# A change to a kernel

A Trainium2 kernel in raw Bass. Each change is traced through the code before it is run; then its result is given, and at the end why.

## The inputs

From the reference program:

~~~python
D_MODEL = 1024
BATCH = 1
SEQ = 256
DEPTH = 2
N_A = DEPTH // 2
N_B = DEPTH - N_A
N_DENSE = (DEPTH + 1) // 2
N_MOE = DEPTH // 2
GLA_HEADS = 4
GLA_DK = D_MODEL // 2 // GLA_HEADS
GLA_DV = D_MODEL // GLA_HEADS
GLA_QK = GLA_HEADS * GLA_DK
GLA_V = GLA_HEADS * GLA_DV
GLA_GATE_RANK = 16
GLA_GATE_NORM = 16.0
GLA_CHUNK = 64
GLA_IN = 2 * GLA_QK + GLA_V + GLA_GATE_RANK + GLA_V
SB_HEADS = 8
SB_HEAD_DIM = D_MODEL // SB_HEADS
SB_BLOCK = 128
FFN_DIM = 2816
N_EXPERTS = 8
TOP_K = 2
EXPERT_DIM = 3584
RMS_EPS = 1e-6
DEPTH_2 = 1
HEAD_DIM = 64
A_HEADS = D_MODEL // 128
B_HEADS = D_MODEL // 256
C_HEADS = D_MODEL // 256
A_DIM = A_HEADS * HEAD_DIM
B_DIM = B_HEADS * HEAD_DIM
C_DIM = C_HEADS * HEAD_DIM
D_MIX = A_DIM + B_DIM + C_DIM
IN_SPLITS = (A_DIM, A_DIM, A_DIM, A_HEADS, 2 * B_DIM, B_DIM, B_HEADS, B_HEADS, B_DIM, C_DIM, C_DIM, C_DIM, C_DIM)
IN_WIDTH = 3 * A_DIM + A_HEADS + 4 * B_DIM + 2 * B_HEADS + 4 * C_DIM
Q_BLOCK = 128
MLSTM_CHUNK = 64
EPS = 1e-6
def setup_inputs(seed=0):
    out = dict(first_inputs(seed))
    for name, value in second_inputs(seed + 1).items():
        if name != "x":
            out[name + "_2"] = value
    return out
def setup_inputs(seed=0):
    import zlib
    import numpy as np
    out = dict(_drawn_inputs(seed))
    spreads = {}
    factors = {'norm_mix_g_2': 2.69,
     'a_q_g_2': 4.95,
     'a_k_g_2': 6.463,
     'out_g_2': 3.938,
     'norm_ffn_g_2': 4.613,
     'ffn_conv_b_2': 4.601}
    for name, (base, spread) in spreads.items():
        noise = np.random.default_rng([zlib.crc32(name.encode()), seed]).standard_normal(out[name].shape)
        drawn = base * np.exp(spread * noise) if base else spread * noise
        out[name] = __import__('jax').numpy.asarray(drawn.astype(out[name].dtype))
    for name, factor in factors.items():
        out[name] = (out[name] * factor).astype(out[name].dtype)
    return out
~~~

## The kernel

This version passes the check below. Parts that the changes do not touch are left out, as marked.

~~~python
def build(nc, IN, out):
    import concourse.bass as bass
    from concourse import mybir
    from contextlib import ExitStack
    F32, F32R, I32 = mybir.dt.float32, mybir.dt.float32r, mybir.dt.int32
    ACT, ALU, AX = mybir.ActivationFunctionType, mybir.AluOpType, mybir.AxisListType
    P = 128
    _, S, D = IN["x"].shape
    TT = S // P
    KD = D // P
    EPS = 1e-6
    NEG = -1e30
    F1 = IN["ffn_w_gate"].shape[2]
    F2 = IN["w_down_2"].shape[1]
    _, NE, _, FE = IN["moe_w_gate"].shape
# ... lines 16 to 25 left out
    EJ = 512
    NEJ = FE // EJ
# ... lines 28 to 41 left out
    with ctx:
        def sb(name, shape, dt=F32):
            return ctx.enter_context(nc.sbuf_tensor(name, shape, dt))
        sems = {}
        def sg(name):
            if name not in sems:
                sems[name] = ctx.enter_context(nc.semaphore(name))
            return sems[name]
# ... lines 50 to 84 left out
        bank = [ctx.enter_context(nc.psum_tensor(f"bank{b}", [P, 512], F32)) for b in range(8)]
        ar_at = [0]
        def ar_reset(at=0):
# ... lines 88 to 95 left out
        at = [0, 0, 0]
# ... lines 97 to 238 left out
        def see(eng, label):
            b, n = turns[label]
            eng.wait_ge(full[b], n + 1)
            return bank[b]
# ... lines 243 to 338 left out
        class Hi(Split):
            def one(self, i):
# ... lines 341 to 346 left out
                nc.scalar.activation(wh[:, i % NW, :], raw[:, i % NR, :], ACT.Copy).then_inc(hi_ready[ph], 1)
# ... lines 348 to 355 left out
        for j in range(NEJ):
# ... lines 357 to 359 left out
        uorder += [("d", NEJ - 1, 0), ("d", NEJ - 1, 1)]
        UC = len(uorder)
# ... lines 362 to 427 left out
        xg = ar(KD * P).rearrange("p (k s) -> p k s", k=KD)
        xgh, xgl = xTh[:, :, 0:P], xTl[:, :, 0:P]
# ... lines 430 to 480 left out
        def _(sp):
# ... lines 482 to 490 left out
            def load_expert(c, e):
                kind, j, k = uorder[c % UC]
                ee = e + c // UC
                to, arrived = moe_raw(c)
                if kind == "d":
# ... lines 496 to 498 left out
                else:
                    src = IN["moe_w_gate" if kind == "g" else "moe_w_up"][0, bass.ds(ee, 1), k * (D // 2):(k + 1) * (D // 2),
# ... lines 501 to 682 left out
        def _(act):
# ... lines 684 to 686 left out
            def split_x(blocks, src=xT, written=None, to=xTh):
                for i, (lab, ix) in enumerate(blocks):
# ... lines 689 to 692 left out
                    A(V.activation(to[ix], src[ix], ACT.Copy), "xh_ready")
# ... lines 694 to 719 left out
            def query(b):
                A(V.activation(g["Q"][:, b * 512:(b + 1) * 512], see(act, ("q", b))[:, :], ACT.Copy, scale=GDK ** -0.5),
                  frees=("q", b))
                hi.upto(pos["q", b] + NW)
            def key(b):
                A(V.activation(g["K"][:, b * 512:(b + 1) * 512], see(act, ("k", b))[:, :], ACT.Copy), frees=("k", b))
# ... lines 726 to 738 left out
            def value(c, t):
                A(V.activation(gv[:, t, c * 512:(c + 1) * 512], see(act, ("v", c, t))[:, :], ACT.Copy), frees=("v", c, t))
# ... lines 741 to 752 left out
            value(0, 0)
            value(0, 1)
            value(1, 0)
            for t in range(TT):
                squares(t, 0)
            value(1, 1)
# ... lines 759 to 769 left out
            def ffn(f, conv):
                for j in range(NJ1):
# ... lines 772 to 781 left out
                        last_tap(0, gp)
                        hi.upto(min(pos[f, j, "g"] + NW, len(pieces) - 1))
                        gone(act, (f, j, "g"))
                        A(V.activation(f_sg[:, j % 2, :], f_cu[:, j % 2, 0:512], ACT.Silu), "silu_" + f)
                        last_tap(1, see(act, (f, j, "u")))
                    else:
                        if j >= 2:
                            act.wait_ge(sg("act_" + f), j - 1)
                        A(V.activation(f_sg[:, j % 2, :], gp[:, :], ACT.Silu), frees=(f, j, "g"))
                    hi.upto(min(pos[f, j, "g"] + NW, len(pieces) - 1))
                    act.wait_ge(sg("act_" + f), j + 1)
                    A(V.activation(acth[:, j % 2, :], f_act[:, j % 2, :], ACT.Copy), "acth_" + f)
                hi.upto(min(pos[f, NJ1 - 1, "d"] + NW - 1, len(pieces) - 1))
            split_x(quarters("n1"))
            hi.upto(pos[("wo", 1), 1] + NW)
            ffn("f1", False)
            norm(lambda t: [("f1", "acc", t, 0), ("f1", "acc", t, 1)])
            split_x(quarters("n2"), written="kv_x")
            hi.upto(pos["sk", 1])
            def value(c, t):
                A(V.activation(sv[:, t, c * 512:(c + 1) * 512], see(act, ("sv", c, t))[:, :], ACT.Copy), frees=("sv", c, t))
            for t in range(TT):
                value(0, t)
            hi.upto(pos[("sv", 0), 1] + NW)
            for b in range(4):
                A(V.activation(skT[:, 2 * b:2 * b + 2, :].rearrange("p h s -> p (h s)"), see(act, ("sk", b))[:, :], ACT.Copy),
                  frees=("sk", b))
                hi.upto(pos["sk", b] + NW)
            for t in range(TT):
                value(1, t)
                split_x(quarters("n2")[2 * t:2 * t + 2], xq)
            hi.upto(pos["sq", 3])
            def decays(hp):
                h2 = slice(2 * hp, 2 * hp + 2)
                for hd in (2 * hp, 2 * hp + 1):
                    A(V.activation(sE[:, hd, :], see(act, ("z", hd))[:, 0:384], ACT.Abs))
                A(V.activation(sE[:, h2, :], sE[:, h2, :], ACT.Exp, scale=-1.0))
            def logs(hp):
                h2 = slice(2 * hp, 2 * hp + 2)
                A(V.activation(sE[:, h2, :], sE[:, h2, :], ACT.Ln, bias=c_one), "sb_ln")
            for b in range(4):
                A(V.activation(sqT[:, 2 * b:2 * b + 2, :].rearrange("p h s -> p (h s)"), see(act, ("sq", b))[:, :],
                               ACT.Copy, scale=float(P) ** -0.5), frees=("sq", b))
                if b < 3:
                    hi.upto(pos["sq", b] + NW)
                if b:
                    decays(b - 1)
                if b == 2:
                    for hp in range(2):
                        logs(hp)
            decays(3)
            for hp in range(2, 4):
                logs(hp)
            for hd in range(SH):
                A(V.activation(sU[:, hd, :], see(act, ("stay", hd))[:, 0:384], ACT.Exp), frees=("stay", hd))
            split_x(head_pairs)
            hi.upto(pos["sq", 3] + NW)
            def moe_hi(at, c):
                s = (M0 + c) % NW
                src, arrived = moe_raw(c)
                act.wait_ge(arrived, at(16 * (PC // NRX), 16 * (c // NRX + 1)))
                if c >= NW:
                    act.wait_ge(sg("moe_used"), at(PC, c - NW + 1))
                V.activation(wh[:, s, :], src, ACT.Copy).then_inc(sg("hi_moe"), 1)
            def at_first(a, b):
                return b
            for c in range(2):
                released(act, N_PRE - NW + c)
                moe_hi(at_first, c)
            norm(lambda t: [("swo", 0, t), ("swo", 1, t)])
            for c in range(2, NW):
                released(act, N_PRE - NW + c)
                moe_hi(at_first, c)
            act.wait_ge(sg("rt_max"), 1)
# ... lines 856 to 866 stand in the diff
                        n = NEJ * i + j
                        act.wait_ge(sg("moe_Tfull"), at(2 * NEJ, n + 1))
                        V.activation(eactTh[:, 4 * (n % 2):4 * (n % 2) + 4, :], bank[4][:, :].rearrange("p (k s) -> p k s", k=4),
                                     ACT.Copy).then_inc(sg("moe_actTh"), 1)
                    for q, (kind, j, k) in enumerate(uorder):
                        c = UC * i + q
                        if kind == "g" and k == 1:
                            n = NEJ * i + j
                            act.wait_ge(sg("moe_used"), at(PC, c + 1))
                            act.wait_ge(sg("moe_act"), at(2 * NEJ, n + 1))
                            V.activation(esg[:, n % 2, :], bank[n % 2][:, :], ACT.Silu).then_inc(sg("moe_silu"), 1)
                        tail = (kind, j, k) == ("d", NEJ - 2, 1)
                        if kind == "g" and k == 1 and j >= 1:
                            actT_hi(j - 1)
                        if (kind, j, k) == ("d", NEJ - 2, 0):
                            actT_hi(NEJ - 1)
                        if kind == "d" and j == NEJ - 1:
                            if k == 0:
                                act.wait_ge(sg("moe_yfull"), at(2, i + 1))
                            else:
                                act.wait_ge(sg("moe_used"), at(PC, UC * (i + 1)))
# ... lines 888 to 893 stand in the diff
                            hi.upto(N_PRE + c + NW - PC)
                        if (kind, j, k) == ("g", 4, 1):
# ... lines 896 to 902 stand in the diff
                A(V.activation(junk, h[:, t, :], ACT.Square, accum_out=ssq[:, 2 * t:2 * t + 1]), "ssq_ready")
                act.wait_ge(sg("hg"), t + 1)
                A(V.activation(junk, xn[:, t, :], ACT.Square, accum_out=ssq[:, 2 * t + 1:2 * t + 2]), "ssq_ready")
            split_x(quarters("n4"))
            for c0, n, to in ((C_AV, AD, b_av), (C_BV, BD, b_bv), (C_BO, BD, b_bo), (C_CI, BD, b_ci), (C_CG, BD, b_cg)):
                act.dma_start(to, IN["b_in_2"][0:1, c0:c0 + n].to_broadcast([P, n])).then_inc(sg("tmb_in"), 16)
            hi.upto(pos["ak", 0])
            act.wait_ge(sg("c_pre"), 1)
            A(V.activation(m["Q"], m["Q"], ACT.Silu))
            A(V.activation(m["K"], m["E"], ACT.Sigmoid, scale=-1.0), "c_sig")
            A(V.activation(m["qt"], m["W"], ACT.Exp, scale=-1.0))
            A(V.activation(lbp, lbp, ACT.Exp), "c_lb")
            A(V.activation(m["qt"], m["qt"], ACT.Ln, bias=c_one), "c_ln")
            hi.upto(pos["ak", 1])
            act.wait_ge(sg("c_ls"), 1)
            A(V.activation(m["W"], m["W"], ACT.Exp), "c_exp")
            act.wait_ge(sg("c_mixd"), 1)
            A(V.activation(m["W"], m["W"], ACT.Ln), "c_ln2")
            act.wait_ge(sg("hl_A"), 1)
            def ahead(i):
                for nm in hl_pieces.get(i - 1, []):
                    if nm in pos:
                        hi.upto(pos[nm] + NW)
                if i == 4:
                    act.wait_ge(sg("row_abs"), 1)
                    A(V.activation(cS[0:72, :], cS[0:72, :], ACT.Exp, scale=-1.0))
                    A(V.activation(mS[0:72, :], mS[0:72, :], ACT.Exp, scale=-1.0))
            exps("hl", m, ahead)
            hi.upto(pos[("av",), 1] + NW)
            act.wait_ge(sg("aqk"), 1)
            A(V.activation(rs[:, 0:4 * S], aq.rearrange("p b s -> p (b s)"), ACT.Square))
            A(V.activation(rs[:, 4 * S:8 * S], ak.rearrange("p b s -> p (b s)"), ACT.Square), "qk_sq")
            A(V.activation(cS[0:72, :], cS[0:72, :], ACT.Ln, bias=c_one[0:72, :]))
            A(V.activation(mS[0:72, :], mS[0:72, :], ACT.Ln, bias=c_one[0:72, :]), "row_ln")
            for i in range(4):
                A(V.activation(rs[:, i * 512:(i + 1) * 512], see(act, ("qkss", i))[:, :], ACT.Ln, scale=1.0 / HD, bias=c_eps),
                  frees=("qkss", i))
            for i in range(2):
                A(V.activation(rs[:, i * 4 * S:(i + 1) * 4 * S], rs[:, i * 4 * S:(i + 1) * 4 * S], ACT.Exp, scale=-0.5), "qk_rstd")
            A(V.activation(cg[:, :, :], cg[:, :, :], ACT.Silu))
            for t in range(TT):
                gone(act, ("bvo", t))
            A(V.activation(bog[:, :, :], bog[:, :, :], ACT.Sigmoid), "gates")
            def probs(hd):
                act.wait_ge(sg("s_max"), hd + 1)
                for t in range(TT):
                    sl = sS[:, hd % 3, 0:P] if t == 0 else sS[:, hd % 3, P:3 * P]
                    k = hd * TT + t
                    A(V.activation(sl, sl, ACT.Exp, bias=nmx[:, k:k + 1], accum_out=asum[:, k:k + 1]), "s_exp")
            probs(0)
            for hd in range(AH):
                if hd + 1 < AH:
                    probs(hd + 1)
                if hd == 2:
                    hi.upto(pos[("w2", 1), 1])
                A(V.activation(pTs[:, hd % 2, :], see(act, ("pT", hd))[:, 0:384], ACT.Copy), frees=("pT", hd))
            act.wait_ge(sg("b_pre"), 12)
            A(V.activation(bc[:, :, :], bc[:, :, :], ACT.Silu), "b_act")
            act.wait_ge(sg("o_fox"), 1)
            A(V.activation(osq[:, 0:TT * AD].rearrange("p (t n) -> p t n", t=TT), o_all[:, :, 0:AD], ACT.Square))
            A(V.activation(osq[:, TT * AD:TT * (AD + BD)].rearrange("p (t n) -> p t n", t=TT), o_all[:, :, AD + BD:D], ACT.Square),
              "o_sq")
            mt = see(act, "mT")[:, :].rearrange("p (a t r) -> p a t r", a=2, t=TT)
            A(V.activation(em.rearrange("p (t h) -> p t h", t=TT), mt[:, 0, :, 0:BH], ACT.Exp, scale=-1.0))
            A(V.activation(iT.rearrange("p (t h) -> p t h", t=TT), mt[:, 1, :, 0:BH], ACT.Copy), frees="mT")
            for hd in range(BH):
                gone(act, ("P2", hd))
                for st in range(TT):
                    sl = Dm[:, hd % 2, 0:S] if st == 0 else Dm[:, hd % 2, S:384]
                    A(V.activation(sl, sl, ACT.Exp, bias=iT[:, st * BH + hd:st * BH + hd + 1]), "d_exp")
            split_x(quarters("yy", True)[0:2])
            act.wait_ge(sg("o_lstm"), 1)
            A(V.activation(osq[:, TT * (AD + BD):TT * D].rearrange("p (t n) -> p t n", t=TT), o_all[:, :, AD:AD + BD], ACT.Square),
              "o_sq")
# ... lines 977 to 983 left out
        def _(dve):
# ... lines 985 to 1258 left out
            C(V.tensor_tensor(cmp1, cmp1, cmp2, ALU.add))
            C(V.tensor_reduce(rank, cmp1, AX.X, ALU.add))
            C(V.tensor_scalar(selx, rank, 1.5, None, ALU.is_lt), "rt_sel")
            C(V.tensor_reduce(mx, lg, AX.X, ALU.max))
            C(V.tensor_tensor(ex, lg, bcast(mx, [P, TT, NE]), ALU.subtract), "rt_max")
            pp = see(dve, "pos")[:, 0:TT * NE].rearrange("p (t e) -> p t e", t=TT)
            C(V.scalar_tensor_tensor(lg, pp, 1.0, selx, ALU.add, ALU.mult), frees="pos")
            for k in range(2):
                C(V.tensor_scalar(pm[:, k * NE:(k + 1) * NE, :], lg.rearrange("p t e -> p e t"), -1.0 - P * k, None, ALU.add))
            iota2 = iota[:, :].unsqueeze(1).to_broadcast([P, TT, P])
            def onehot(u, value):
                pmu = pm[:, bass.ds(u, 1), :].rearrange("p a t -> p (a t)")
                V.tensor_tensor(oh, iota2, pmu.unsqueeze(2).to_broadcast([P, TT, P]), ALU.is_equal).then_inc(sg("moe_oh"), 1)
                dve.wait_ge(sg("moe_oh"), value)
            def gates_now(u):
                V.tensor_copy(gnow, gt[:, bass.ds(u, 1), :].rearrange("p a t -> p (a t)")).then_inc(sg("moe_gates"), 1)
            def gather_out(half, b, value):
                dve.wait_ge(sg("moe_xgfull"), value)
                V.tensor_tensor(xg[:, 4 * half:4 * half + 4, :], b[:, :].rearrange("p (k s) -> p k s", k=4),
                                cols("ffn_norm", KD + 4 * half, 4).unsqueeze(2).to_broadcast([P, 4, P]),
                                ALU.mult).then_inc(sg("moe_xg"), 1)
            def xg_lo(half, value):
                hs = slice(4 * half, 4 * half + 4)
                dve.wait_ge(sg("moe_xh"), value)
                V.tensor_tensor(xgl[:, hs, :], xg[:, hs, :], xgh[:, hs, :].bitcast(F32), ALU.subtract).then_inc(sg("moe_xl"), 1)
            onehot(0, 1)
            C(V.tensor_reduce(cmax[0:1, 0:1], see(dve, "cnt")[0:1, 0:NE], AX.X, ALU.max), frees="cnt")
            C(V.tensor_scalar(cmax[0:1, 1:2], cmax[0:1, 0:1], P + 0.5, float(NPAIR), ALU.is_gt, ALU.mult))
            C(V.tensor_copy(more_i[0:1, 0:1], cmax[0:1, 1:2]), "more_ready")
            tick("moe_act")
            tick("moe_act")
            tick("moe_h")
            for half in range(2):
                gather_out(half, bank[7 if half == 0 else 0], half + 1)
            for half in range(2):
                xg_lo(half, half + 1)
            dve.wait_ge(sg("rt_exp"), 1)
            C(V.tensor_tensor(ex, ex, selx, ALU.mult))
            C(V.tensor_reduce(exs, ex, AX.X, ALU.add))
            C(V.reciprocal(exs, exs))
            for k in range(2):
                C(V.tensor_tensor(gt[:, k * NE:(k + 1) * NE, :], ex.rearrange("p t e -> p e t"),
                                  exs.unsqueeze(1).to_broadcast([P, NE, TT]), ALU.mult))
            gates_now(0)
            for c in range(2, NW):
                moe_lo_one(at_first, c)
            def experts(at, more_follow):
                for i in range(2):
                    def actT_lo(j):
                        n = NEJ * i + j
                        ks = slice(4 * (n % 2), 4 * (n % 2) + 4)
                        dve.wait_ge(sg("moe_actTh"), at(2 * NEJ, n + 1))
                        V.tensor_tensor(eactTl[:, ks, :], bank[4][:, :].rearrange("p (k s) -> p k s", k=4),
                                        eactTh[:, ks, :].bitcast(F32), ALU.subtract).then_inc(sg("moe_actTl"), 1)
                    def weights_lo(q):
                        if UC * i + q + NW < PC or more_follow:
                            moe_lo_one(at, UC * i + q + NW)
                    for q, (kind, j, k) in enumerate(uorder[:-2]):
                        if kind == "g" and k == 1 and j >= 1:
                            actT_lo(j - 1)
                        if (kind, j, k) == ("d", NEJ - 2, 0):
                            actT_lo(NEJ - 1)
                        if kind == "u" and k == 1:
                            n = NEJ * i + j
                            dve.wait_ge(sg("moe_used"), at(PC, UC * i + q + 1))
                            dve.wait_ge(sg("moe_silu"), at(2 * NEJ, n + 1))
                            V.tensor_tensor(eact[:, n % 2, :], esg[:, n % 2, :], bank[2 + n % 2][:, :],
                                            ALU.mult).then_inc(sg("moe_act"), 1)
                        weights_lo(q)
                        if not more_follow and UC * i + q + NW >= PC:
                            lo.upto(N_PRE + UC * i + q + NW - PC)
                        if kind == "u" and k == 1 and j == 4:
                            dve.wait_ge(sg("moe_ohfull"), at(2, i + 1))
                            V.tensor_copy(ghot, bank[7][:, S:S + 1]).then_inc(sg("moe_ghot"), 1)
# ... lines 1333 to 1347 stand in the diff
                        hs = h[:, t, half * 512:(half + 1) * 512]
                        V.tensor_tensor(hs, hs, bank[(7, 4, 5, 6)[q]][:, :], ALU.add).then_inc(sg("moe_h"), 1)
                    weights_lo(UC - 2)
                    weights_lo(UC - 1)
            more = pairs(dve, experts)
            dve.wait_ge(sg("fg_in"), 16)
            for t in range(TT):
                dve.wait_ge(sg("moe_h"), more * 8 + (8 * NPAIR + 1 - (TT - 1 - t)))
                C(V.tensor_tensor(xn[:, t, :], h[:, t, :], fgain, ALU.mult), "hg")
            def both_means(t):
                a, b = slice(2 * t, 2 * t + 1), slice(2 * t + 1, 2 * t + 2)
                dve.wait_ge(sg("ssq_ready"), ssqs[0] + 2 * (t + 1))
                C(V.tensor_scalar(ms[:, a], ssq[:, a], 1.0 / D, EPS, ALU.mult, ALU.add))
                C(V.tensor_scalar(ms[:, b], ssq[:, b], 1.0 / D, None, ALU.mult))
                C(V.scalar_tensor_tensor(ms[:, b], ms[:, a], EPS, ms[:, b], ALU.mult, ALU.add), "ms_ready")
            def scale_both(t):
                root()
                C(V.tensor_scalar(xn[:, t, :], xn[:, t, :], rstd[:, 2 * t + 1:2 * t + 2], None, ALU.mult), "xn_ready")
            both_means(0)
            scale_both(0)
            both_means(1)
            ssqs[0] += 2 * TT
            tile_first("n4", [(xT, "norm_mix_g_2", 0)], lambda: scale_both(1))
            for t in range(TT):
                C(V.scalar_tensor_tensor(h[:, t, :], h[:, t, :], rstd[:, 2 * t:2 * t + 1], fgain, ALU.mult, ALU.mult))
            lo.upto(N_PRE + NW - 1)
            dve.wait_ge(sg("mix_zero"), 1)
            def fm_bias(dst, lab, nm, r0):
                C(V.tensor_tensor(dst, see(dve, lab)[:, :].rearrange("p (e s) -> p e s", e=2),
                                  bcast(cols(nm, r0, 2), [P, 2, S]), ALU.add), frees=lab)
            q3 = m["Q"].rearrange("p (e s) -> p e s", e=2)
            f3 = m["E"].rearrange("p (e s) -> p e s", e=2)
            fm_bias(q3, ("cqf", 0), "cqf_b", 0)
            lo.upto(pos["aq", 1])
            fm_bias(f3, ("cqf", 1), "cqf_b", 2)
            lbl = cols("lb_logits_2", 0, 2)
            C(V.tensor_tensor(lbp, lbl, lbl, ALU.subtract))
            C(V.scalar_tensor_tensor(m["W"], m["E"], -1.0, m["E"], ALU.mult, ALU.max), "c_pre")
            dve.wait_ge(sg("c_lb"), 1)
            C(V.reciprocal(lb1, lbp))
            C(V.tensor_tensor(lbp, lbp, lb1, ALU.mult))
            C(V.tensor_tensor(lbp, lbp, lbp, ALU.subtract))
            C(V.tensor_scalar(lbp, lbp, 0.0, None, ALU.max))
            C(V.tensor_scalar(lb1, lbp, -1.0, 1.0, ALU.mult, ALU.add))
            dve.wait_ge(sg("c_ln"), 1)
            C(V.scalar_tensor_tensor(m["A"], m["E"], 0.0, m["qt"], ALU.min, ALU.subtract))
            C(V.tensor_scalar(m["W"], m["A"], -1.0, 80.0, ALU.mult, ALU.min), "c_ls")
            C(V.memset(m["E"], 0.0))
            C(V.memset(m["qt"], 0.0))
            dve.wait_ge(sg("c_exp"), 1)
            for b in range(2):
                bs = slice(b * S, (b + 1) * S)
                C(V.tensor_scalar(m["W"][:, bs], m["W"][:, bs], lbp[:, b:b + 1], lb1[:, b:b + 1], ALU.mult, ALU.add))
                C(V.tensor_scalar(m["K"][:, bs], m["K"][:, bs], lb1[:, b:b + 1], None, ALU.mult))
            tick("c_mixd")
            dve.wait_ge(sg("c_ln2"), 1)
            C(V.tensor_tensor(m["A"], m["A"], m["W"], ALU.add), "hl_A")
            rw = slice(0, 72)
            dve.wait_ge(sg("tmb_in"), 16 * 5)
            for t in range(TT):
                ps = see(dve, ("cig", t))
                C(V.tensor_tensor(ci[:, t, :], ps[:, 0:BD], b_ci, ALU.add), "ci")
                C(V.tensor_tensor(cg[:, t, :], ps[:, BD:2 * BD], b_cg, ALU.add), frees=("cig", t))
            def projections(i):
                for nm in hl_pieces.get(i, []):
                    if nm == "rows":
                        for lab in ("cf", "bi", "bf"):
                            see(dve, lab)
                        C(V.memset(xT[:, 0:5, :], 0.0))
                        for lab, dst, k in (("cf", ncS, 0), ("bi", iF, 1), ("bf", nM, 2)):
                            C(V.tensor_scalar(dst[rw, :], see(dve, lab)[rw, 0:S], vT[rw, 0, R_G + 2 + k:R_G + 3 + k], None, ALU.add),
                              frees=lab)
                        C(V.scalar_tensor_tensor(cS[rw, :], ncS[rw, :], -1.0, ncS[rw, :], ALU.mult, ALU.max))
                        C(V.scalar_tensor_tensor(mS[rw, :], nM[rw, :], -1.0, nM[rw, :], ALU.mult, ALU.max), "row_abs")
# ... lines 1422 to 1529 left out
        def _(pe):
            T = nc.tensor
            def take(label):
# ... lines 1533 to 1535 left out
                return bank[b]
# ... lines 1537 to 1595 left out
            def out_proj(nm, between={}):
                def part(c, t, half):
                    lab, i = (nm, c, t), pos[(nm, c), half]
                    ps = take(lab) if half == 0 else bank[turns[lab][0]]
# ... lines 1600 to 1732 left out
            def ffn(f):
                def down(j):
# ... lines 1735 to 1738 left out
                    for t in range(TT):
                        for half in range(2):
                            lab = (f, "acc", t, half)
                            ps = take(lab) if j == 0 else bank[turns[lab][0]]
# ... lines 1743 to 1768 left out
                gone(pe, ("sk", hd // 2))
                gone(pe, ("sq", hd // 2))
                ps = take(("z", hd))
                T.matmul(ps[:, 0:S], skT[:, hd, 0:P], sqT[:, hd, :], start=True, stop=True)
                done(T.matmul(ps[:, S:384], skT[:, hd, P:S], sqT[:, hd, P:S], start=True, stop=True), ("z", hd))
            def sums(hd):
                pe.wait_ge(sg("sb_keep"), hd + 1)
                ps = take(("stay", hd))
                T.matmul(ps[:, 0:384], ident[:, :], sU[:, hd, :], start=True, stop=False)
                T.matmul(ps[:, 0:P], nafter[:, :], sT[:, hd, 0:P], start=False, stop=False)
                T.matmul(ps[:, P:S], nafter[:, :], sT[:, hd, P:S], start=False, stop=False)
                T.matmul(ps[:, P:S], nones, sT[:, hd, S:384], start=False, stop=False)
                done(T.matmul(ps[:, S:384], nafter[:, :], sT[:, hd, S:384], start=False, stop=True), ("stay", hd))
            for b in range(4):
                fm(("sq", b), b == 0)
                if b:
                    for hd in (2 * b - 2, 2 * b - 1):
                        scores(hd)
            pe.wait_ge(sg("masks2"), 1)
            pe.wait_ge(sg("nones"), 1)
            sums(0)
            for hd in (SH - 2, SH - 1):
                scores(hd)
            for hd in range(1, SH):
                sums(hd)
            for c in range(2):
                for t in range(TT):
                    gone(pe, ("sv", c, t))
            for hp in range(SH // 2):
                ps = take(("so", hp))
                for i in range(2):
                    hd = 2 * hp + i
                    pe.wait_ge(sg("sb_wm"), hd + 1)
                    vs = slice(hd * P, (hd + 1) * P)
                    T.matmul(ps[:, i * S:i * S + P], sv[:, 0, vs], sU[:, hd, 0:P], start=True, stop=True)
                    T.matmul(ps[:, i * S + P:(i + 1) * S], sv[:, 0, vs], sU[:, hd, P:S], start=True, stop=False)
                    ins = T.matmul(ps[:, i * S + P:(i + 1) * S], sv[:, 1, vs], sU[:, hd, S:384], start=False, stop=True)
                done(ins, ("so", hp))
            out_proj("swo")
            norm("n3")
            pe.wait_ge(sg("rt_in"), 16)
            ps = take("lg")
            for t in range(TT):
                x_done("n3", [t])
                for k in range(KD):
                    ins = T.matmul(ps[:, t * NE:(t + 1) * NE], xT[:, k, t * P:(t + 1) * P], wrt[:, k, :],
                                   start=(k == 0), stop=(k == KD - 1))
            done(ins, "lg")
            pe.wait_ge(sg("rt_sel"), 1)
            ps = take("pos")
            T.matmul(ps[:, 0:NE], before3[:, 0, :], selx[:, 0, :], start=True, stop=True)
            T.matmul(ps[:, NE:2 * NE], before3[:, 1, :], selx[:, 0, :], start=True, stop=False)
            done(T.matmul(ps[:, NE:2 * NE], before3[:, 0, :], selx[:, 1, :], start=False, stop=True), "pos")
            ps = take("cnt")
            T.matmul(ps[:, 0:NE], before3[:, 1, :], selx[:, 0, :], start=True, stop=False)
            done(T.matmul(ps[:, 0:NE], before3[:, 1, :], selx[:, 1, :], start=False, stop=True), "cnt")
            for b in range(8):
                pe.wait_ge(freed[b], uses_before_moe[b])
            def gather(half, b):
                for k in range(4):
                    kk = 4 * half + k
                    for t in range(TT):
                        ins = T.matmul(b[:, k * P:(k + 1) * P], xn[:, t, kk * P:(kk + 1) * P], oh[:, t, :],
                                       start=(t == 0), stop=(t == TT - 1))
                ins.then_inc(sg("moe_xgfull"), 1)
            pe.wait_ge(sg("moe_oh"), 1)
            gather(0, bank[7])
            gather(1, bank[0])
            def used(ins):
                ins.then_inc(sg("moe_used"), 1)
            def experts(at, more_follow):
                def here(c, k):
                    moe_split(pe, at, c)
                    return of(wh, M0 + c, k), of(wl, M0 + c, k)
# ... lines 1843 to 1848 stand in the diff
                                ins = mm3(b[:, :], xgh[:, kk, :], xgl[:, kk, :], h_[:, k, :], l_[:, k, :], kk == 0, kk == KD - 1)
                            used(ins)
                    def transposed(j):
                        n = NEJ * i + j
                        pe.wait_ge(sg("moe_act"), at(2 * NEJ, n + 3))
                        for k in range(4):
                            ins = T.transpose(bank[4][:, k * P:(k + 1) * P], eact[:, n % 2, k * P:(k + 1) * P], ident[:, :])
                        ins.then_inc(sg("moe_Tfull"), 1)
                    def down(j, between=None):
                        n = NEJ * i + j
                        pe.wait_ge(sg("moe_actTl"), at(2 * NEJ, n + 1))
                        for part in range(2):
                            if part and between is not None:
                                between()
                            h_, l_ = here(UC * i + upos["d", j, part], 2)
                            for k in range(2):
                                kk = 4 * (n % 2) + 2 * part + k
                                for half in range(2):
                                    hs = slice(half * 512, (half + 1) * 512)
                                    ins = mm3(bank[5 + half][:, :], eactTh[:, kk, :], eactTl[:, kk, :], h_[:, k, hs], l_[:, k, hs],
                                              j == 0 and part == 0 and k == 0, False)
                            used(ins)
                    def last_down():
                        n = NEJ * i + NEJ - 1
                        pe.wait_ge(sg("moe_actTl"), at(2 * NEJ, n + 1))
                        for half in range(2):
                            hs = slice(half * 512, (half + 1) * 512)
                            for part in range(2):
                                h_, l_ = here(UC * i + upos["d", NEJ - 1, part], 2)
                                for k in range(2):
                                    kk = 4 * (n % 2) + 2 * part + k
                                    ins = mm3(bank[5 + half][:, :], eactTh[:, kk, :], eactTl[:, kk, :], h_[:, k, hs], l_[:, k, hs],
                                              False, part == 1 and k == 1)
                                if half:
                                    used(ins)
                            if half == 0:
                                ins.then_inc(sg("moe_yfull"), 1)
                    def scatter(t, half, b):
                        hs = slice(half * 512, (half + 1) * 512)
# ... lines 1888 to 1894 stand in the diff
                        gate_up(bank[n % 2], "g", j)
                        if j == 1:
                            pe.wait_ge(sg("moe_h"), at(8, 4 * i + 1))
                        if j:
                            transposed(j - 1)
                        gate_up(bank[2 + n % 2], "u", j)
                        if j == NEJ - 1:
                            down(j - 1, lambda: transposed(NEJ - 1))
                        elif j:
                            down(j - 1)
                        if j == 3:
                            pe.wait_ge(sg("moe_gates"), at(2, i + 1))
                            for t in range(TT):
                                T.transpose(bank[7][:, t * P:(t + 1) * P], oh[:, t, :], ident[:, :])
                            for t in range(TT):
                                ins = T.matmul(bank[7][:, S:S + 1], oh[:, t, :], gnow[:, t:t + 1], start=(t == 0), stop=(t == TT - 1))
                            ins.then_inc(sg("moe_ohfull"), 1)
# ... lines 1912 to 1923 stand in the diff
            pe.wait_ge(sg("more_ready"), 1)
            for pair in range(NPAIR - 2):
                experts(lambda a, b: pair * a + b, True)
            more = pe.value_load(more_i[0:1, 0:1], min_val=0, max_val=NPAIR)
            with pe.Fori(0, more + 1) as again:
                experts(lambda a, b: again * a + ((NPAIR - 2) * a + b), True)
            experts(lambda a, b: more * a + ((NPAIR - 1) * a + b), False)
            pe.wait_ge(sg("moe_h"), more * 8 + (8 * NPAIR + 1))
            norm("n4")
            x_first()
            tm(("cig",), [0])
            x_rest()
            tm(("cig",), [1])
            for b in range(2):
                fm(("cqf", b))
            def rows():
                pe.wait_ge(sg("ws_in"), 96)
                for i, nm in enumerate(("cf", "bi", "bf")):
                    ps = take(nm)
                    for k in range(KD):
                        ins = T.matmul(ps[0:72, 0:S], ws[:, k, WS0[i]:WS0[i] + 72], xT[:, k, :], start=(k == 0), stop=(k == KD - 1))
                    done(ins, nm)
            def project(i):
                for nm in hl_pieces.get(i, []):
                    if nm == "rows":
                        rows()
                    elif nm[0] == "av":
                        tm(("av",), [nm[1]])
                    else:
                        fm(nm)
            levels("hl", m, False, project, lambda: pe.wait_ge(sg("hl_A"), 1))
            tm(("bvo",), [0])
            pe.wait_ge(sg("qk_sq"), 1)
            for i in range(4):
                done(T.matmul(take(("qkss", i))[:, :], pair64[:, :], rs[:, i * 512:(i + 1) * 512], start=True, stop=True),
                     ("qkss", i))
            tm(("bvo",), [1])
            pe.wait_ge(sg("ci"), TT)
            for t in range(TT):
                ps = take(("co", t))
                for hd in range(CH):
                    b, hf = hd // 2, hd % 2
                    o = ps[:, hd * HD:(hd + 1) * HD]
                    cs = slice(hd * HD, (hd + 1) * HD)
                    if t:
                        T.matmul(o, m["crs"][:, hf * 256 + b * P:hf * 256 + (b + 1) * P], ci[:, 0, cs], start=True, stop=False)
                    ins = T.matmul(o, m["att"][:, hf, (2 * t + b) * P:(2 * t + b + 1) * P], ci[:, t, cs], start=(t == 0), stop=True)
                done(ins, ("co", t))
            pe.wait_ge(sg("qk_n"), 2)
            pe.wait_ge(sg("c_rows"), 1)
            ao = [take(("ao", t)) for t in range(TT)]
            def fox_scores(hd):
                b, r = hd // 2, slice(64 * (hd % 2), 64 * (hd % 2) + 64)
                ps = take(("s", hd))
                for t in range(TT):
                    o, ks = (ps[:, 0:P], slice(0, P)) if t == 0 else (ps[:, P:3 * P], slice(0, S))
                    T.matmul(o, aq[r, b, t * P:(t + 1) * P], ak[r, b, ks], start=True, stop=False)
                    ins = T.matmul(o, sel[r, hd, :], ncS[r, ks], start=False, stop=True)
                done(ins, ("s", hd))
            def fox_values(hd):
                gone(pe, ("pT", hd))
                cs = slice(hd * HD, (hd + 1) * HD)
                i0 = T.matmul(ao[0][:, cs], pTs[:, hd % 2, 0:P], av[:, 0, cs], start=True, stop=True)
                T.matmul(ao[1][:, cs], pTs[:, hd % 2, P:S], av[:, 0, cs], start=True, stop=False)
                i1 = T.matmul(ao[1][:, cs], pTs[:, hd % 2, S:384], av[:, 1, cs], start=False, stop=True)
                if hd == AH - 1:
                    done(i0, ("ao", 0))
                    done(i1, ("ao", 1))
            def fox_transposes(hd):
                ps = take(("pT", hd))
                pe.wait_ge(sg("s_exp"), TT * (hd + 1))
                for i in range(3):
                    ins = T.transpose(ps[:, i * P:(i + 1) * P], sS[:, hd % 3, i * P:(i + 1) * P], ident[:, :])
# ... lines 1997 to 2050 left out
def kernel(**inputs):
# ... lines 2052 to 2057 left out
    for name, a in inputs.items():
        a = np.ascontiguousarray(a)
        arrays[f"in_{name}"] = a
        aps[name] = nc.dram_tensor(f"in_{name}", a.shape, mybir.dt.from_np(a.dtype), kind="ExternalInput").ap()
    shape = inputs["x"].shape
    out = nc.dram_tensor("out_0", shape, mybir.dt.float32, kind="ExternalOutput").ap()
# ... lines 2064 to 2066 left out
~~~

## The check

Each version is built for the chip and then run in the instruction-level simulator with its race detector on. The run must end, and the outputs must be finite and agree with the reference within bounds. A version can fail by a data race, a semaphore race, a deadlock, NaN or inf, wrong values, a read of memory that it has not written, or a refusal by the build. The simulator fills memory that was never written with NaN and refuses most reads of bytes that still belong to an earlier tile.

## Change 1, to the kernel above

~~~diff
--- before.py
+++ after.py
@@ -856,11 +856,11 @@
             A(V.activation(ex[:, :, :], ex[:, :, :], ACT.Exp), "rt_exp")
             act.dma_start(fgain, IN["final_norm"].rearrange("(a d) -> a d", a=1).to_broadcast([P, D])).then_inc(sg("fg_in"), 16)
             act.wait_ge(sg("more_ready"), 1)
-            def xg_hi(value):
-                for half in range(2):
-                    act.wait_ge(sg("moe_xg"), value + half)
-                    V.activation(xgh[:, 4 * half:4 * half + 4, :], xg[:, 4 * half:4 * half + 4, :], ACT.Copy).then_inc(sg("moe_xh"), 1)
-            xg_hi(1)
+            def xg_hi(half, value):
+                act.wait_ge(sg("moe_xg"), value)
+                V.activation(xgh[:, 4 * half:4 * half + 4, :], xg[:, 4 * half:4 * half + 4, :], ACT.Copy).then_inc(sg("moe_xh"), 1)
+            for half in range(2):
+                xg_hi(half, half + 1)
             def experts(at, more_follow):
                 for i in range(2):
                     def actT_hi(j):
@@ -888,6 +888,8 @@
                             act.wait_ge(sg("moe_ghot"), at(2, i + 1))
                             V.activation(eyh[:, k * 512:(k + 1) * 512], bank[5 + k][:, :], ACT.Copy,
                                          scale=ghot).then_inc(sg("moe_yh"), 1)
+                            if k == 1:
+                                xg_hi(1, at(4, 2 * i + 4))
                         if c + NW < PC or more_follow:
                             moe_hi(at, c + NW)
                         else:
@@ -896,7 +898,7 @@
                             act.wait_ge(sg("moe_ohfull"), at(2, i + 1))
                             V.activation(ohT[:, :], bank[7][:, 0:S], ACT.Copy).then_inc(sg("moe_ohT"), 1)
                         if tail:
-                            xg_hi(at(4, 2 * i + 3))
+                            xg_hi(0, at(4, 2 * i + 3))
             more = pairs(act, experts, hi)
             for t in range(TT):
                 act.wait_ge(sg("moe_h"), more * 8 + (8 * NPAIR + 1 - (TT - 1 - t)))
@@ -1333,15 +1335,15 @@
                             gates_now(at(2, i + 1))
                             onehot(at(2, i + 1), at(2, i + 2))
                         if (kind, j, k) == ("d", NEJ - 2, 1):
-                            for half in range(2):
-                                gather_out(half, bank[7] if half == 0 else bank[(NEJ * (i + 1)) % 2], at(4, 2 * i + 3 + half))
-                            for half in range(2):
-                                xg_lo(half, at(4, 2 * i + 3 + half))
+                            gather_out(0, bank[7], at(4, 2 * i + 3))
+                            xg_lo(0, at(4, 2 * i + 3))
                     for half in range(2):
                         hs = slice(half * 512, (half + 1) * 512)
                         dve.wait_ge(sg("moe_yh"), at(4, 2 * i + half + 1))
                         V.scalar_tensor_tensor(eyl[:, hs], bank[5 + half][:, :], ghot, eyh[:, hs].bitcast(F32),
                                                ALU.mult, ALU.subtract).then_inc(sg("moe_yl"), 1)
+                    gather_out(1, bank[(NEJ * (i + 1)) % 2], at(4, 2 * i + 4))
+                    xg_lo(1, at(4, 2 * i + 4))
                     for q in range(4):
                         t, half = q % 2, q // 2
                         dve.wait_ge(sg("moe_scfull"), at(8, 4 * i + q + 1))
@@ -1843,6 +1845,8 @@
                 for i in range(2):
                     def gate_up(b, kind, j):
                         for half in range(2):
+                            if kind == "g" and j == 0:
+                                pe.wait_ge(sg("moe_xl"), at(4, 2 * i + 1 + half))
                             h_, l_ = here(UC * i + upos[kind, j, half], 4)
                             for k in range(4):
                                 kk = 4 * half + k
@@ -1888,7 +1892,6 @@
                         T.matmul(b[:, :], ohT[:, t * P:(t + 1) * P], eyh[:, hs], start=True, stop=False)
                         T.matmul(b[:, :], ohT[:, t * P:(t + 1) * P], eyl[:, hs],
                                  start=False, stop=True).then_inc(sg("moe_scfull"), 1)
-                    pe.wait_ge(sg("moe_xl"), at(4, 2 * i + 2))
                     for j in range(NEJ):
                         n = NEJ * i + j
                         pe.wait_ge(sg("moe_act"), at(2 * NEJ, n + 1))
@@ -1912,12 +1915,12 @@
                     pe.wait_ge(sg("moe_oh"), at(2, i + 2))
                     pe.wait_ge(sg("moe_ohT"), at(2, i + 1))
                     gather(0, bank[7])
-                    gather(1, bank[(NEJ * (i + 1)) % 2])
                     last_down()
-                    pe.wait_ge(sg("moe_xg"), at(4, 2 * i + 4))
+                    pe.wait_ge(sg("moe_xg"), at(4, 2 * i + 3))
                     pe.wait_ge(sg("moe_yl"), at(4, 2 * i + 1))
                     scatter(0, 0, bank[7])
                     scatter(1, 0, bank[4])
+                    gather(1, bank[(NEJ * (i + 1)) % 2])
                     pe.wait_ge(sg("moe_yl"), at(4, 2 * i + 2))
                     scatter(0, 1, bank[5])
                     scatter(1, 1, bank[6])
~~~

### Trace

1. The hunks, in diff order.
 - ACT preamble: `xg_hi` now takes one half and a value. It touches `xg`, `xgh`, `moe_xg` and `moe_xh`; the first calls use values 1 and 2.
 - ACT, last down piece: after the `eyh` copy of k 1, `xg_hi(1, at(4, 2 * i + 4))` is added.
 - ACT tail: `xg_hi(0, at(4, 2 * i + 3))` does half 0 only.
 - DVE: half 0 of `gather_out`/`xg_lo` stays at ("d", NEJ-2, 1). Half 1 moves behind both `eyl` writes and reads `bank[(NEJ * (i + 1)) % 2]`.
 - PE `gate_up`: for g, j 0, it waits `moe_xl` at 2i+1+half before each half.
 - PE: the wait for `moe_xl` at 2i+2 ahead of the j loop is removed.
 - PE end of expert: `gather(1, ...)` moves behind the first two scatters, and the wait on `moe_xg` falls from 2i+4 to 2i+3.

2. Counts. The preamble gives `moe_xg`, `moe_xh` and `moe_xl` the values 1 and 2. In expert i 0 half 0 produces 3 and half 1 produces 4; in i 1 they produce 5 and 6. The next pair adds 4 through `at(4, ...)`, so its i 0 waits for 4+1 and 4+2, which are 5 and 6. Each of these semaphores has a single incrementing engine (DVE, ACT and DVE), and the halves stay in order 0, 1. `moe_xgfull` rises on PE in the order `gather(0)`, `gather(1)`. The numbers agree and no wait can be met by the wrong half.

3. Does the new order deadlock? With i 0, PE runs `gather(0, bank[7])` and `last_down`, then waits for `moe_xg` 3 and `moe_yl` 1. DVE reaches `gather_out(0)` on `moe_xgfull` 3 and gives `moe_xg` 3. ACT at `tail` does `xg_hi(0)` and gives `moe_xh` 3, so `xg_lo(0)` proceeds. ACT then waits for `moe_yfull` and copies `eyh` half 0. Its `moe_hi(at, c + NW)` at piece UC-2 waits for `moe_used` UC-1, which `last_down` gives in its second half without needing ACT's later work. ACT copies `eyh` half 1.
 DVE writes `eyl` twice, giving `moe_yl` 1 and 2, then waits for `moe_xgfull` 4. PE reaches `gather(1)` after needing only `moe_yl` 1. `moe_xg` 4, `moe_xh` 4 and `xg_lo(1)` follow, and PE's remaining scatters need `moe_yl` 2, already given. There is no cycle in the printed lines.

4. Are `xgh` and `xgl` still being read when half 1 is rewritten? Before that `xg_hi`, ACT has waited for `moe_used` at `UC * (i + 1)`, which covers every gate and up matmul of the expert. `xg_lo(1)` follows `moe_xh`, so it is behind that too. Half 0 depends on `gather(0)`, which PE issues after all gate and up pieces; the Trainium skill states that matmuls complete in program order. These are ordered.

5. Is `oh` overwritten before the later `gather(1)` reads it? The next `onehot` is on DVE, behind `gather_out(1)`, which waits for `moe_xgfull` 2i+4, so `gather(1)` has completed. `xn` is rewritten only after `pairs`, and no `gather(1)` is left unread by DVE there. This closes.

6. Is each scatter bank free? `bank[7]` held `gather(0)`, and `moe_xg` 2i+3 shows it was read. `bank[4]` was last read by `actT_lo`, whose `moe_actTl` `last_down` waits for. Banks 5 and 6 are read by ACT into `eyh` and by DVE into `eyl`; `moe_yl` 2i+1 and 2i+2 come after both, since DVE waits for `moe_yh` first. Two scatters precede `gather(1)`, but into banks 7 and 4. These hold.

7. Is the bank of `gather(1)` free when written, and kept until it is read? FE is 3584, so NEJ is 7. For i 0 the bank is `bank[7 % 2]`, `bank[1]`. Its last gate use was n 5, whose Silu read was finished before `moe_act` for n 5 rose, which earlier `transposed` waits have covered. The write is safe.
 The reader is DVE's `gather_out(1, bank[1], ...)`, after which `moe_xg` becomes 4. The next writer of `bank[1]` is the next expert's first gate: i 1, j 0, n 7, `gate_up(bank[n % 2], "g", j)`, again `bank[1]`. Its half 0 issues matmuls for kk 0 to 3, with the start flag at kk 0. The question is which wait holds that half back until DVE has read the bank.

8. PE's waits between `gather(1)` and that matmul, taken in turn:
 - `moe_yl` 2: DVE incremented this before `gather_out(1)` in its stream, so it says nothing about the read.
 - `moe_act` at n+1, 8: two ticks plus six products, long past.
 - `moe_xl` at 2·1+1+0, 3: this is `xg_lo(0)`, done at ("d", NEJ-2, 1), before `gather_out(1)`.
 - `here(UC + upos["g", 0, 0], 4)`: the weight split of that piece. DVE makes piece c+NW at step c, so piece UC is made at q = UC-NW. `for c in range(2, NW)` points to NW above 2, which puts q at UC-3 or earlier, inside `uorder[:-2]` and before the moved read. The body of `moe_split` and the value of NW are left out; a wait for piece UC, as its argument suggests, would not cover the read.
 - `moe_h` is waited for only at j 1, after both halves of gate j 0.
 The wait for `moe_xl` 4, which would imply the read of `bank[1]`, comes only with half 1 of the gate, after half 0 has already written the bank.

9. The removed lines were what protected this. Before, `moe_xg` at 2i+4 stood ahead of the scatters and `moe_xl` at 2i+2 of the new expert ahead of every gate matmul; either one proved half 1 read. Now neither stands before half 0.
 The PE queue places the gate behind `gather(1)` and two scatters, but that orders PE with itself, not with DVE's read. DVE may well finish first by time, as the scatters are long, yet no semaphore says so. The Trainium skill's PSUM page says that a TensorE write and a VectorE read of one bank and quadrant must be guarded, and that the hardware does not arbitrate.

10. The first expert is not exposed: the preamble runs both `gather_out` calls before `xg_lo(0)`, so `moe_xl` 1 covers the read of `bank[0]`. Every later expert is: i 0 to i 1 on `bank[1]`, and i 1 to the next pair's i 0 on `bank[0]` (14 % 2 is 0, n is 0). The last expert has no following gate.

11. Weighing. Counts, liveness, operands, `oh`, `xgh`, `xgl` and banks 4 to 7 close. One fault is left: half 0 of the next expert's first gate writes the bank that DVE's late `gather_out(1)` reads, with nothing ordering the two. It first arises at the turn from expert 0 to expert 1. A race detector should report it even if the timing happens to favour the read; wrong values would be only the secondary effect. The forecast is a data race on PSUM. What remains uncertain is the left-out body of `moe_split` and the value of NW.

Verdict before the run: it fails with a data race (chance of passing: 9 in 100).

### Result

The version failed with a data race.

~~~text
PsumBankConflict: PSUM bank conflict (core 0): DVE READ(bank1) and the earlier PE WRITE(bank1) both use PSUM bank 1, partitions 0-31, and nothing orders them: the earlier instruction is PE instruction #3193 and engine DVE is only synchronized with PE instructions through #3177.
Prior Instruction I-10335 :  PE Matmult out=[dt.float32@bank1_set:[[512, 128], [1, 512]]] in=[dt.float32r@wh_set+7680:[[8192, 128], [1, 512]], dt.float32r@xTl_set+768:[[2048, 128], [1, 128]]] start_tensor_calc=False stop_tensor_calc=False tile_size=(128, 128) tile_position=(0, 0)  update:S[moe_used]++1
Current Instruction I-4997 : DVE TensorTensor wait:S[moe_xgfull]>=R[DVE_tmp_4994] out=[dt.float32@arena_set+1170:[[11392, 128], [1, 512]]] in=[dt.float32@bank1_set:[[512, 128], [1, 512]], dt.float32@vT_set+44:[[384, 128], [1, 4], [0, 128]]] op=AluOpType.mult  update:S[moe_xg]++1
~~~

## Trying a fix

Steps 7 to 9 found this fault: DVE's I-4997 is `gather_out(1, ...)` on `bank1`; PE's I-10335, #3193, reads `xTl_set+768`, kk 3, so gate half 0. PE needs a `moe_xg` wait there; waiting for `moe_xl` would also hold half 0 for the split.

~~~diff
--- before.py
+++ after.py
@@ -1893,4 +1893,5 @@
                         T.matmul(b[:, :], ohT[:, t * P:(t + 1) * P], eyl[:, hs],
                                  start=False, stop=True).then_inc(sg("moe_scfull"), 1)
+                    pe.wait_ge(sg("moe_xg"), at(4, 2 * i + 2))
                     for j in range(NEJ):
                         n = NEJ * i + j
~~~

Expert i 0 waits for `moe_xg` 2, expert i 1 for 4 and the next pair for 6: each count is the preceding `gather_out(1)`. That read needs `gather(1)` and earlier work only, all issued before the new wait, so no cycle forms. DVE alone raises `moe_xg`, in order. Half 1 still waits separately for `moe_xl`. A second fault in a left-out line is the remaining risk, and looks small. Chance of passing: 91 in 100.

The patched version passed the check.

The patched version passed in the simulator, and was not run on a chip. The run confirms that the `moe_xg` wait orders the bank read and ends without a deadlock. The patch cures the fault. Half 0 of the next expert's first gate can no longer overlap DVE's read of half 1, an overlap the shared bank forbids anyway. It still need not wait for half 1's split, and the late `gather(1)` stays.

## Why change 1 failed

The rule comes from the PSUM page of the Trainium skill: accesses by two engines to one bank and quadrant need an order that a semaphore gives, since the hardware does not arbitrate. Before the change, `moe_xg` at 2i+4 ahead of the scatters and `moe_xl` at 2i+2 ahead of the next expert's gates gave it. A chip is exposed too, by collision or by reading overwritten data (not run).

The trace in hindsight. The forecast was right, and step 8 decided it.

Step 9 left open that DVE "may well finish first by time"; in the run the PE write came first. Step 8 rested partly on the left-out body of `moe_split`, and the result shows that its wait does not order the read. Which pair of experts was running is not printed. The patched version keeps the bank and adds the missing wait.

To carry over. When a PSUM read is moved later, or a wait that covered it is removed or split, check that some wait ahead of another engine's next write to that bank and quadrant still proves the read done.
